# A change to a kernel

A Trainium2 kernel in raw Bass. Each change is traced through the code before it is run; then its result is given, and at the end why.

## The inputs

From the reference program:

~~~python
D_MODEL = 2048
BATCH = 1
SEQ = 256
DEPTH = 2
HEAD_DIM = 128
MLA_HEADS = 4
MLA_Q_LORA = 512
MLA_KV_LORA = 256
MLA_NOPE = 128
MLA_ROPE = 64
MLA_V = 128
FOX_HEADS = 4
NSA_HEADS = 8
NSA_KV_GROUPS = 2
NSA_GQA = NSA_HEADS // NSA_KV_GROUPS
NSA_CMP_LEN = 32
NSA_CMP_STRIDE = 16
NSA_CMP_HIDDEN = 512
NSA_SLC_BLOCK = 64
NSA_TOPK = 16
NSA_WINDOW = 512
NSA_SLC_Q_BLOCK = 64
W_MLA = MLA_HEADS * MLA_V
W_FOX = FOX_HEADS * HEAD_DIM
W_NSA = NSA_HEADS * HEAD_DIM
D_MIX = W_MLA + W_FOX + W_NSA
NSA_KV = NSA_KV_GROUPS * HEAD_DIM
IN_SPLITS = (MLA_Q_LORA, MLA_KV_LORA, MLA_ROPE,
             W_FOX, W_FOX, W_FOX, FOX_HEADS,
             W_NSA, NSA_KV, NSA_KV, NSA_KV, NSA_KV, NSA_KV, NSA_KV, 3 * NSA_HEADS)
IN_COLS = sum(IN_SPLITS)
Q_BLOCK = 128
ROPE_THETA = 500000.0
PARTIAL_ROT = HEAD_DIM // 4
D_FF = 4 * D_MODEL
MAX_POS_OFFSET = 1024
EPS = 1e-6
NEG = -1e30
BIG = 1e30
kernel_name = 'hybrid_mla_fox_nsa_block'
f32 = jnp.float32
~~~

The reference program's inputs, by name, type and shape:

~~~text
x: float32 [1, 256, 2048]
c: float32 [1, 2048]
positions: int32 [1, 256]
ada_w: float32 [2, 2048, 12288]
ada_b: float32 [2, 12288]
norm_mix: float32 [2, 2048]
norm_mlp: float32 [2, 2048]
w_in: float32 [2, 2048, 4956]
fox_b_f: float32 [2, 4]
mla_q_norm: float32 [2, 512]
mla_w_uq: float32 [2, 512, 768]
mla_kv_norm: float32 [2, 256]
mla_w_ukv: float32 [2, 256, 1024]
nsa_pos_k: float32 [2, 32, 128]
nsa_pos_v: float32 [2, 32, 128]
nsa_cmp_k_w1: float32 [2, 4096, 512]
nsa_cmp_k_w2: float32 [2, 512, 128]
nsa_cmp_v_w1: float32 [2, 4096, 512]
nsa_cmp_v_w2: float32 [2, 512, 128]
out_norm: float32 [2, 2048]
w_out: float32 [2, 2048, 2048]
mlp_w1: float32 [2, 2048, 8192]
mlp_w2: float32 [2, 8192, 2048]
final_norm: float32 [2048]
~~~

## The kernel

This version passes the check below. Parts that the changes do not touch are left out, as marked.

~~~python
import numpy as np
from contextlib import ExitStack
import concourse.bass as bass
from concourse import mybir
F32 = mybir.dt.float32
F32R = mybir.dt.float32r
I32 = mybir.dt.int32
ALU = mybir.AluOpType
ACT = mybir.ActivationFunctionType
AX = mybir.AxisListType
P = 128
D = 2048
SEQ = 256
LAYERS = 2
KT = D // P
FF = 4 * D
EPS = 1e-6
NEG = -1e30
MLA_SCALE = (128 + 64) ** -0.5
HEAD_SCALE = 128 ** -0.5
THETA = 500000.0
TWO_PI = 2 * np.pi
CHUNKS = {
# ... lines 24 to 31 left out
ORDER = []
# ... lines 33 to 42 left out
CLUSTER = 2
CLUSTER_LAST = {}
# ... lines 45 to 49 left out
FRONT = len(ORDER)
assert FRONT == 158 and ORDER.count("cw1") == 32, FRONT
OUT_KT = [0, 2, 8, 10, 12, 14, 4, 6]
OUT_SPLIT = {0: "omla0", 2: "omla1", 4: "ofox0", 6: "ofox1", 8: "onsa0", 10: "onsa1", 12: "onsa2", 14: "onsa3"}
SUPERS = 4
MLP_LEN = SUPERS * 64
LAYER = FRONT + MLP_LEN
RING, RAW = 4, 7
ALL = LAYERS * LAYER
def mlp_order():
    out = []
    for b in range(4):
        for ch in range(3):
            out += [(0, ch)] * 2
    out += [(0, ch) for ch in range(3, 8) for p in range(8)]
    return out + [(s, ch) for s in range(1, SUPERS) for ch in range(8) for p in range(8)]
PIECES = []
# ... lines 67 to 72 left out
SPLIT_PIECES = [Q for Q, (l, chunk, p) in enumerate(PIECES) if chunk != "cw1"]
LO_NO = {Q: i for i, Q in enumerate(SPLIT_PIECES)}
def acc_of(chunk):
    return CHUNKS[chunk][3] if type(chunk) is str else (8 * chunk[0] + chunk[1] + 1) % 3
LAST_PIECE, ACC_USE = {}, {}
# ... lines 78 to 83 left out
UNITS = [("mla", h) for h in range(4)] + [("slc", 7), ("win", 7)] + \
        [("slc", 0), ("slc", 1), ("slc", 2), ("win", 0), ("win", 1), ("win", 2)] + \
        [("slc", h) for h in range(3, 7)] + [("win", h) for h in range(3, 7)] + [("fox", h) for h in range(4)]
NU = len(UNITS)
UNIT_NO = {u: i for i, u in enumerate(UNITS)}
SLOTS = [0, 1, 2, 3, 4, 5, None, None] + list(range(6, 20)) + [None, None] + list(range(20, 24)) + [None, None]
SLOT_AT = [62, 65, 68, 71, 74, 77, 80, 83] + [95, 97, 99, 101, 103, 105, 109, 110, 112, 113, 114, 115, 117, 118] + \
          [120, 121] + [128, 129, 131, 133, 135, 137]
assert len(SLOTS) == len(SLOT_AT)
NQ_T = {0: "nqa0", 1: "nqa0", 2: "nqa1", 3: "nqb0", 4: "nqb0", 5: "nqb1", 6: "nqb1", 7: "nq7"}
PE_PRE, PE_POST, SIDE = {}, {}, {}
T_NO, T_BANK = {}, {}
ADA_BLOCKS = []
def side(Q, step, prio):
    SIDE.setdefault(Q, []).append((prio, len(SIDE[Q]), step))
def t_step(l, at, name, side_at, bank=0, prio=2, pre=False):
    (PE_PRE if pre else PE_POST).setdefault(at, []).append(("T", l, name))
    T_BANK[l, name] = bank
    side(side_at, ("T", l, name), prio)
def spread(n, first, last, skip=()):
    at = [q for q in range(first, last + 1) if q not in skip]
    return [at[(i * len(at)) // n] for i in range(n)]
def ada_block(l, kind, b, at):
    block = len(ADA_BLOCKS)
    ADA_BLOCKS.append((l, kind, b))
    for i, q in enumerate(at):
        if q is not None:
            side(q, ("ada", 16 * block + i), 5)
    return block
# ... lines 113 to 131 left out
for l in range(LAYERS):
    F = l * LAYER
    M = F + FRONT
# ... lines 135 to 175 left out
    for part in range(3):
        PE_POST.setdefault(F + 109 + part, []).append(("csc", l, part))
    def block_at(la, kind, b, first, last, name):
        at = spread(16, first, last, cw1_at)
        ada_block(la, kind, b, at)
        if name:
            if name in ("adaM1", "adaM2") or kind in "GH":
                steps.append((at[-1] - F, name))
            else:
                steps.append((at[-1] - F, name + "a"))
                steps.append((at[-1] - F + (3 if kind == "M" or b == 0 else 1), name + "b"))
    if l == 0:
        block_at(0, "M", 0, 22, 53, "adaM0")
        block_at(0, "G", 0, 58, 85, "rowG0")
        block_at(0, "G", 1, 91, 113, "rowG1")
        block_at(0, "M", 1, 115, 130, "adaM1")
        block_at(0, "M", 2, 132, 147, "adaM2")
    else:
        block_at(1, "G", 0, F + 4, F + 30, "rowG0")
        block_at(1, "G", 1, F + 40, F + 105, "rowG1")
        block_at(1, "H", 0, F + 118, F + 142, "rowH0")
    steps = [s for i, s in sorted(enumerate(steps), key=lambda e: (e[1][0], e[0]))]
    for q, name in steps:
        t_step(l, F + q, name, F + q + 3)
    for s, q in enumerate(SLOT_AT):
        PE_POST.setdefault(F + q, []).append(("slot", l, s))
        side(F + q + 3, ("slot", l, s), 3)
        side(F + q + 4, ("exp", l, s), 1)
    side(F + 86, ("rms", l, "omla"), 4)
    side(F + 125, ("rms", l, "onsa"), 4)
    side(F + 126, ("decay", l), 4)
    side(F + 141, ("rms", l, "ofox"), 4)
    side(F + 40, ("cw2", l), 4)
    for b, q in ((0, 66 if l == 0 else 20), (1, 106)):
        side(F + q, ("gate_bias", l, "G", b), 5)
    for b, q in ((0, 89 if l == 0 else 34), (1, 117)):
        side(F + q, ("gate_out", l, "G", b), 5)
        side(F + 124 + b, ("gate_in", l, "G", b), 5)
    for b, q in ((0, 8 if l == 0 else -14), (1, 10)):
        side(M + q, ("gate_bias", l, "H", b), 5)
    for j, q in enumerate((148, 150, 152)):
        side(F + q, ("resid", l, f"wo{j}", j), 0)
        side(F + q + 1, ("square", l, "n2", j), 1)
    border(M, l, "wo3", l, "n2")
    for b in range(1, 4):
        t_step(l, M + 6 * b - 5, f"n2_{2 * b}", M + 6 * b - 2, 0)
        t_step(l, M + 6 * b - 4, f"n2_{2 * b + 1}", M + 6 * b - 1, 1)
    side(M + 6, ("fill", l, "n2", 2), 0)
# ... lines 224 to 248 left out
    for la, kind, b, first, last, name in blocks:
# ... lines 250 to 272 left out
BORDERS = [FRONT, LAYER, LAYER + FRONT, ALL]
HALF_NO = {(0, "wo3"): 1, (0, (SUPERS - 1, 7)): 2, (1, "wo3"): 3, (1, (SUPERS - 1, 7)): 4}
PACKS = 2
T_COUNT = [PACKS, 0]
# ... lines 277 to 280 left out
PE_POST = moved
for Q in range(ALL):
    for kind, l, name in PE_PRE.get(Q, []) + PE_POST.get(Q, []):
# ... lines 284 to 288 left out
SPLIT_KINDS = ("n1_", "n2_", "cq0", "cq1", "ckv0", "ofox", "omla", "onsa", "u0_", "u1_", "u2_", "u3_")
SPLIT_NO, X_NO, RESIDUALS = {}, {}, 0
# ... lines 291 to 306 left out
DVE_ORDER = [("ada", n) for n in range(16)] + DVE_ORDER
assert [n for k, n in DVE_ORDER if k == "ada"] == list(range(16 * len(ADA_BLOCKS))), "tiles out of order"
TILES = 16 * len(ADA_BLOCKS)
FIRST_RING = 8
FIRST_TILES = 64
BLOCK_NO = {b: i for i, b in enumerate(ADA_BLOCKS)}
def ada_of(l, name):
    if name[:4] == "next":
        return BLOCK_NO[1, name[4], int(name[5])]
    return BLOCK_NO[l, name[3], int(name[4])]
COLUMNS_NO = {}
for la, kind, b in ADA_BLOCKS:
    if kind in "AM":
        COLUMNS_NO[la, "1" if kind == "A" else "2", b] = len(COLUMNS_NO) + 1
ADA_LAST = {}
# ... lines 322 to 325 left out
DVE_AT = {e: i for i, e in enumerate(DVE_ORDER)}
LOADS = []
# ... lines 328 to 330 left out
IN_RING = [e for e in DVE_ORDER if e[0] == "lo" and e[1] in LO_NO or e[0] == "ada" and e[1] >= FIRST_TILES]
RING_NO = {e: i for i, e in enumerate(IN_RING)}
# ... lines 333 to 346 left out
Y_SLOT, Y_NO, Y_BEFORE = {}, {}, {}
# ... lines 348 to 361 left out
Y_LAST_T = {"cq": "cq1", "ckv": "kr", "kc": "kcT", "vc": "ks", "uq0": "uq0r", "uq1": "uq1r", "vs": "kw", "kv0": "k0",
            "kv1": "k1", "nqa": "nqa1", "nqb": "nqb1", "fq": "fq1", "fk": "fk1"}
Y_LAST_SPLIT = {"cq": "cq1", "ckv": "ckv0"}
# ... lines 365 to 369 left out
GATES = [("G", 0), ("G", 1), ("H", 0), ("H", 1)]
RMS = [(0, "n1", None)]
# ... lines 372 to 374 left out
GAINS = 54
G_MIX, G_MLP, G_OUT, G_Q, G_KV = 0, 16, 32, 48, 52
def trunk(nc, x, c, positions, inv_freq, ada_w, ada_b, norm_mix, norm_mlp, w_in, fox_b_f, mla_q_norm, mla_w_uq,
          mla_kv_norm, mla_w_ukv, nsa_pos_k, nsa_pos_v, cmp_k_w1, cmp_k_w2, cmp_v_w1, cmp_v_w2,
          out_norm, w_out, mlp_w1, mlp_w2, final_norm, out):
    with ExitStack() as ctx:
        def sb(name, shape, dt=F32):
            return ctx.enter_context(nc.sbuf_tensor(name, shape, dt))
        def sem(name):
            return ctx.enter_context(nc.semaphore(name))
        X = sb("X", [P, 2, D])
# ... lines 386 to 404 left out
        halves = sb("halves", [P, 2])
        fbias = sb("fbias", [P, LAYERS, 4])
        cmask = sb("cmask", [P, 2, 16])
        any_ok = sb("any_ok", [P, 2])
        Rsel = sb("Rsel", [32, P])
        I2 = sb("I2", [P, 32])
        bmask = sb("bmask", [P, 8])
        small = sb("small", [P, 176])
        ss, ms, rstd, mhalf = small[:, 0:2], small[:, 2:4], small[:, 4:6], small[:, 6:8]
        pos_f = small[:, 8:10]
        nmax = small[:, 16:24].rearrange("p (u b) -> p u b", u=4)
        psums = small[:, 24:32].rearrange("p (u b) -> p u b", u=4)
        fac = small[:, 32:34]
        lf = small[:, 40:48].rearrange("p (m h) -> p m h", m=2)
        lfa = small[:, 48:56].rearrange("p (m h) -> p m h", m=2)
        lfb = small[:, 56:64].rearrange("p (m h) -> p m h", m=2)
        gates = small[:, 64:112].rearrange("p (m h r) -> p m h r", m=2, h=8)
        cmx, csum = small[:, 112:128], small[:, 128:144]
        ss4 = small[:, 144:152].rearrange("p (m j) -> p m j", m=2)
        asum = small[:, 164:172]
        lf8 = small[:, 112:128].rearrange("p (m r) -> p m r", m=2)
        SS = {name: small[:, 152 + 2 * i:154 + 2 * i] for i, name in enumerate(("cq", "ckv", "omla", "onsa", "ofox"))}
        def area(at, n):
            return arena[:, at:at + n]
        MQ, O_MLA = area(0, 1024).rearrange("p (h t) -> p h t", h=4), area(0, 1024).rearrange("p (h m n) -> p h m n", h=4, m=2)
        MQR, MKR = (area(at, 512).rearrange("p (a t) -> p a t", a=2) for at in (1024, 5888))
# ... lines 431 to 433 left out
        MK = area(1792, 1024).rearrange("p (h t) -> p h t", h=4)
        hpre, hid = area(1792, 512), area(2304, 128).rearrange("p (j r) -> p j r", j=4)
        hx, ht, kcmp = area(2432, 128), area(2560, 128), area(2688, 32)
        FK = area(1792, 1024).rearrange("p (h t) -> p h t", h=4)
        MV = area(2816, 1024).rearrange("p (m n) -> p m n", m=2)
        VBD = area(2816, 1024).rearrange("p (h n) -> p h n", h=8)
        FV = area(2816, 1024).rearrange("p (m n) -> p m n", m=2)
        GTM = area(1792, 2048)
        KS, KW = (area(3840 + 512 * i, 512).rearrange("p (g t) -> p g t", g=2) for i in range(2))
        VS, VW = (area(4864 + 512 * i, 512).rearrange("p (m n) -> p m n", m=2) for i in range(2))
        junk_o = [area(3840, 1024), area(4864, 1024)]
        decay_k = [area(4352 + 1024 * (hh // 2) + 256 * (hh % 2), 256) for hh in range(4)]
        NQ = area(5888, 2048).rearrange("p (h t) -> p h t", h=8)
        GTA, FNB = area(5888, 2048), area(5888, 2048)
        blk = [area(at, 1024).rearrange("p (l r) -> p l r", l=32) for at in (6400, 7936)]
        ONSA = area(7936, 2048).rearrange("p (h m n) -> p h m n", h=8, m=2)
        ONSA_T = area(7936, 2048).rearrange("p (h t) -> p h t", h=8)
# ... lines 451 to 453 left out
        FQ, O_FOX = area(11520, 1024).rearrange("p (h t) -> p h t", h=4), area(11520, 1024).rearrange("p (h m n) -> p h m n", h=4, m=2)
# ... lines 455 to 458 left out
        pair = ctx.enter_context(nc.psum_tensor("pair", [P, 2, 512], F32))
        acc = [ctx.enter_context(nc.psum_tensor(f"acc{i}", [P, 2, 512], F32)) for i in range(2)] + [pair]
        bank_S = pair[:, 0, :].rearrange("p (a t) -> p a t", a=4)
        bank_PT = pair[:, 1, :].rearrange("p (a t) -> p a t", a=4)
        bank_T = ctx.enter_context(nc.psum_tensor("bank_T", [P, 2, SEQ], F32))
        bank_O = ctx.enter_context(nc.psum_tensor("bank_O", [P, 2, SEQ], F32))
        BANKS = [bank_T, bank_O]
        FLAT = [b[:, :, :].rearrange("p a t -> p (a t)") for b in BANKS]
        packed, c_landed, loaded, consts, x_landed = sem("packed"), sem("c_landed"), sem("loaded"), sem("consts"), sem("x_landed")
        raw_landed = [sem(f"raw_landed{i}") for i in range(RAW)]
        cw1_landed = [sem(f"cw1_landed{i}") for i in range(CW1_RING)]
        hi_done, lo_done, piece_used = sem("hi_done"), sem("lo_done"), sem("piece_used")
        acc_free = [sem(f"acc_free{i}") for i in range(3)]
        first_landed = [sem(f"first_landed{i}") for i in range(FIRST_RING)]
        ada_used = sem("ada_used")
        t_full, t_free = [sem("t_full"), sem("o_full")], [sem("t_free"), sem("o_free")]
        y_full = [sem("y_full0"), sem("y_full1")]
        v_hi, split_done, first_pair = sem("v_hi"), sem("split_done"), sem("first_pair")
        x_done, x_squared = sem("x_done"), sem("x_squared")
        sumsq, meansq, rstd_done = sem("sumsq"), sem("meansq"), sem("rstd_done")
        s_scores, s_max, s_exp = sem("s_scores"), sem("s_max"), sem("s_exp")
        s_pt, s_ptev, s_pv, s_oev = sem("s_pt"), sem("s_ptev"), sem("s_pv"), sem("s_oev")
        fz, fe, fl, fmin, decay_done = sem("fz"), sem("fe"), sem("fl"), sem("fmin"), sem("decay_done")
        gate_in, gate_e = sem("gate_in"), sem("gate_e")
        gelu_in, gelu_t, hid_done, hpre_done = sem("gelu_in"), sem("gelu_t"), sem("hid_done"), sem("hpre_done")
        cmp_x, cmp_e, cmp_p = sem("cmp_x"), sem("cmp_e"), sem("cmp_p")
        cw2_landed, fn_landed = sem("cw2_landed"), sem("fn_landed")
        gate_bias = {k: sem(f"gate_bias{k[0]}{k[1]}") for k in GATES}
        gate_sent = {k: sem(f"gate_sent{k[0]}{k[1]}") for k in GATES}
        gate_landed = {k: sem(f"gate_landed{k[0]}{k[1]}") for k in GATES}
        gate_rows = nc.dram_tensor("gate_rows", (LAYERS * 2, D), F32, kind="Internal").ap()
        o_ready, out_act, out_dve, stored = sem("o_ready"), sem("out_act"), sem("out_dve"), sem("stored")
        half_done, gain_done = sem("half_done"), sem("gain_done")
        dve_own, pool_own, tri_done = sem("dve_own"), sem("pool_own"), sem("tri_done")
# ... lines 493 to 497 left out
        def t_no(l, name):
            return T_NO[l, name]
        def t_is_free(l, name):
            return t_free[T_BANK[l, name]], T_NO[l, name] + 1
        def t_is_full(l, name):
            return t_full[T_BANK[l, name]], T_NO[l, name] + 1
        def chunk_done(l, chunk):
            return LAST_PIECE[l, chunk] + 1
        def acc_out(l, chunk):
            return acc_free[acc_of(chunk)], ACC_USE[l, chunk] + 1
        def split_value(l, name):
            return SPLIT_NO[l, name] + 1
        def y_value(l, name):
            return y_full[Y_SLOT[l, name]], Y_NO[l, name] + 1
        def y_slot(l, name):
            return ybuf[:, Y_SLOT[l, name]]
        def y_half(l, name, t):
            return ybuf[:, Y_SLOT[l, name], :, 256 * t:256 * t + 256]
        def rms_no(l, name, m=None):
            return RMS.index((l, name, m))
        def sums_no(l, name):
            return 10 * l + 2 * ("cq", "ckv", "omla", "onsa", "ofox").index(name) + 2
        def quarter(l, name):
            m = "ab".index(name[3])
            return ybuf[:, Y_SLOT[l, f"{name[:2]}y0{name[3]}"], m, :].rearrange("p (k t) -> p k t", k=4)
        def gains(l, at, n):
            return gcols[:, l * GAINS + at:l * GAINS + at + n]
        def unit(l, u):
            return l * NU + u + 1
        def free_y(eng, l, name):
            before = Y_BEFORE[l, name]
            if before is not None and before[0] == l and before[1] in Y_LAST_T:
                eng.wait_ge(*t_is_full(l, Y_LAST_T[before[1]]))
                if before[1] in Y_LAST_SPLIT:
                    eng.wait_ge(split_done, split_value(l, Y_LAST_SPLIT[before[1]]))
# ... lines 533 to 535 left out
            def slot_free(what, n):
                i = RING_NO[what, n]
                if i >= RAW:
                    before, k = IN_RING[i - RAW]
                    if before == "ada":
                        sp.wait_ge(ada_used, k + 1)
                    else:
                        sp.wait_ge(lo_done, LO_NO[k] + 1)
                return i % RAW
# ... lines 545 to 599 left out
        def _(pool):
            n = 0
            gp = nc.gpsimd
            def link(ins):
                nonlocal n
                n += 1
                ins.then_inc(pool_own, 1)
                pool.wait_ge(pool_own, n)
            def select(out_, fill, base, pattern, mult, op=ALU.is_ge):
                link(gp.affine_select(out=out_, in_=out_, compare_op=op, fill=fill, base=base, pattern=pattern,
                                      channel_multiplier=mult))
# ... lines 611 to 647 left out
        def _(act):
# ... lines 649 to 652 left out
            act.wait_ge(t_free[0], 1)
            a.activation(silu_c[:], gcols[:, LAYERS * GAINS:], ACT.Exp, scale=-1.0).then_inc(silu_e, 1)
            for l in range(LAYERS):
                o = l * GAINS
# ... lines 657 to 663 left out
            def hi(Q, n):
                i, at = RING_NO["lo", Q], LO_NO[Q]
                act.wait_ge(raw_landed[i % RAW], 16 * (i // RAW + 1))
                if at >= RING:
                    act.wait_ge(piece_used, SPLIT_PIECES[at - RING] + 1)
                a.activation(w_hi[:, at % RING, :, 0:n], w_raw[:, i % RAW, :, 0:n], ACT.Copy).then_inc(hi_done, 1)
            def x_squares(k, j, halves=(0, 1)):
                if k:
                    act.wait_ge(x_squared, 8 * k + 2 * j + halves[0])
                for m in halves:
                    a.activation(junk[m], X[:, m, 512 * j:512 * j + 512], ACT.Square, accum_out=ss4[:, m, j:j + 1]
                                 ).then_inc(x_squared, 1)
            def squares(l, name, srcs, junks):
                for m in range(2):
                    if junks[0] is junks[1] and m:
                        act.wait_ge(sumsq, sums_no(l, name) - 1)
                    a.activation(junks[m], srcs[m], ACT.Square, accum_out=SS[name][:, m:m + 1]).then_inc(sumsq, 1)
            def split_hi(l, name, v, dst, scales, shifts=None):
                bank, free = T_BANK[l, name], t_free[T_BANK[l, name]]
                act.wait_ge(*t_is_full(l, name))
                for k in range(2):
                    if shifts is None:
                        ins = a.activation(v[:, k, :], BANKS[bank][:, k, :], ACT.Copy, scale=scales[:, k:k + 1])
                    else:
                        ins = a.activation(v[:, k, :], BANKS[bank][:, k, :], ACT.Identity, scale=scales[:, k:k + 1],
                                           bias=shifts[:, k:k + 1])
                ins.then_inc(free, 1)
                act.wait_ge(*t_is_free(l, name))
                a.activation(dst, v, ACT.Copy).then_inc(v_hi, 1)
            def split_hi_quarter(l, name):
                nonlocal pairs
# ... lines 695 to 700 left out
                for half in range(2):
# ... lines 702 to 704 left out
                    if half:
                        ins.then_inc(free, 1)
                        act.wait_ge(*t_is_free(l, name))
                    else:
                        ins.then_inc(first_pair, 1)
                        pairs += 1
                        act.wait_ge(first_pair, pairs)
                    a.activation(hT_hi[:, 2 * half:2 * half + 2, P * m:P * m + P], v[:, 2 * half:2 * half + 2, :], ACT.Copy
                                 ).then_inc(v_hi, 1)
            def turn_out(l, name, dst, n, scale=1.0):
                act.wait_ge(*t_is_full(l, name))
                a.activation(dst, FLAT[0][:, 0:n], ACT.Copy, scale=scale).then_inc(t_free[0], 1)
            def flat(ap):
                return ap.rearrange("p a t -> p (a t)")
            def t_out(l, name):
# ... lines 720 to 767 left out
                elif name in ("hid0", "hid1"):
                    j = int(name[-1])
                    act.wait_ge(gelu_in, l * 2 + j + 1)
                    a.activation(ht, ht, ACT.Tanh, scale=float(np.sqrt(2 / np.pi))).then_inc(gelu_t, 1)
                elif name == "csc":
                    act.wait_ge(cmp_x, l + 1)
# ... lines 774 to 776 left out
                elif name[0] == "u" and name[2] == "_":
# ... lines 778 to 781 left out
                    act.wait_ge(*t_is_free(l, name))
                    a.activation(uT_hi[:, 2 * t:2 * t + 2, :], v, ACT.Copy).then_inc(v_hi, 1)
            def relu(l, s, j):
                act.wait_ge(piece_used, chunk_done(l, (s, j)))
                if j == 0 and s:
                    act.wait_ge(x_done, X_NO[l, (s - 1, 7)])
                if j >= 2:
                    act.wait_ge(split_done, split_value(l, f"u{s}_{2 * j - 3}"))
                a.activation(y_slot(l, (s, j)), acc[acc_of((s, j))][:, :, :], ACT.Relu
                             ).then_inc(y_full[Y_SLOT[l, (s, j)]], 1)
                act.wait_ge(*y_value(l, (s, j)))
                act.sem_inc(acc_free[acc_of((s, j))], 1)
            def slot(l, s):
                b = SLOTS[s - 1] if s >= 1 else None
                if b is not None:
                    act.wait_ge(s_pt, unit(l, b))
                    a.activation(PTb[:, b % 2, :], bank_PT[:, 0:3, :].rearrange("p a t -> p (a t)"), ACT.Copy
                                 ).then_inc(s_ptev, 1)
            def exps(l, s):
                u = SLOTS[s]
                if u is not None:
                    act.wait_ge(s_max, unit(l, u))
                    a.activation(Pb[:, u % 2, 0:128], bank_S[:, 0, :], ACT.Exp, bias=nmax[:, u % 4, 0:1],
                                 accum_out=psums[:, u % 4, 0:1])
                    a.activation(Pb[:, u % 2, 128:384], bank_S[:, 1:3, :].rearrange("p a t -> p (a t)"), ACT.Exp,
                                 bias=nmax[:, u % 4, 1:2], accum_out=psums[:, u % 4, 1:2]).then_inc(s_exp, 1)
            def evac(l, name):
                a_ = acc[acc_of(name)]
                if name == "fv":
                    act.wait_ge(*t_is_full(l, "co3"))
                    act.wait_ge(piece_used, chunk_done(l, name))
                    a.activation(FV, a_[:, :, :], ACT.Copy).then_inc(acc_free[acc_of(name)], 1)
                elif name in ("cq", "ckv", "kc", "vc", "nqb"):
                    n = CHUNKS[name][2]
                    y = y_slot(l, name)
                    free_y(act, l, name)
                    act.wait_ge(piece_used, chunk_done(l, name))
                    a.activation(y[:, :, 0:n], a_[:, :, 0:n], ACT.Copy).then_inc(acc_free[acc_of(name)], 1)
                    if name in ("cq", "ckv"):
                        width = 512 if name == "cq" else 256
# ... lines 822 to 831 left out
                elif name in ("kv0", "kv1"):
# ... lines 833 to 837 left out
                    a.activation(MV[:, :, 256 * j:256 * j + 256].rearrange("p m (h d) -> p m h d", h=2),
                                 src[:, :, :, 128:256], ACT.Copy).then_inc(y_full[Y_SLOT[l, name]], 1)
                    act.wait_ge(*y_value(l, name))
                    act.sem_inc(acc_free[acc_of(name)], 1)
                elif name == "vs":
# ... lines 843 to 845 left out
                    a.activation(VS, a_[:, :, 0:256], ACT.Copy)
                    a.activation(y[:, :, 0:256], a_[:, :, 256:512], ACT.Copy).then_inc(acc_free[acc_of(name)], 1)
                elif name in ("fq", "fk"):
                    y = y_slot(l, name)
                    free_y(act, l, name)
                    act.wait_ge(piece_used, chunk_done(l, name))
                    a.activation(y, a_[:, :, :], ACT.Copy).then_inc(y_full[Y_SLOT[l, name]], 1)
                    act.wait_ge(*y_value(l, name))
                    act.sem_inc(acc_free[acc_of(name)], 1)
            def rms(l, name):
                last = {"omla": ("mla", 3), "onsa": ("win", 6), "ofox": ("fox", 3)}[name]
                act.wait_ge(s_oev, unit(l, UNIT_NO[last]))
                if name == "onsa":
                    act.wait_ge(*t_is_free(l, "co3"))
# ... lines 860 to 869 left out
            def hidden(l, j):
                act.wait_ge(piece_used, cw1_done(l, j))
                if j:
                    act.wait_ge(*t_is_full(l, "hid0"))
                    a.activation(hpre, acc[1][:, 1, :], ACT.Copy).then_inc(acc_free[1], 1)
                else:
                    a.activation(hpre, acc[1][:, 0, :], ACT.Copy).then_inc(hpre_done, 1)
            def cw1_done(l, j):
                at = [Q for Q in range(l * LAYER, l * LAYER + FRONT) if PIECES[Q][1] == "cw1"]
                return at[16 * j + 15] + 1
            def bias_gate(l, kind, b):
                if kind == "H":
                    act.wait_ge(s_pv, unit(l, UNIT_NO["fox", 3]))
                at = (2 if kind == "G" else 5) * D + 1024 * b
                for t in range(4):
                    act.dma_start(gate_sum[kind, b][32 * t:32 * t + 32],
                                  ada_b[l:l + 1, at + 256 * t:at + 256 * t + 256].broadcast_to([32, 256])
                                  ).then_inc(gate_bias[kind, b], 16)
            def gate_row(l, kind, b):
                return gate_rows[2 * l + (kind == "H"), 1024 * b:1024 * b + 1024]
            def send_gate(l, kind, b):
                act.wait_ge(*t_is_free(l, f"row{kind}{b}"))
                act.dma_start(gate_row(l, kind, b).rearrange("(t n) -> t n", t=4), gate_sum[kind, b][0:P:32, :]
                              ).then_inc(gate_sent[kind, b], 16)
            def fetch_gate(l, kind, b):
                act.wait_ge(gate_sent[kind, b], 16 * l + 16)
                if kind == "G":
                    act.wait_ge(s_scores, unit(l, UNIT_NO["win", 6]))
                else:
                    act.wait_ge(s_pv, unit(l, UNIT_NO["fox", 3]))
                to = (GTA if kind == "G" else GTM)[:, 1024 * b:1024 * b + 1024]
                row = gate_row(l, kind, b).rearrange("(a n) -> a n", a=1)
                act.dma_start(to, row.broadcast_to([P, 1024])).then_inc(gate_landed[kind, b], 16)
            def fill_first(j):
                free_y(act, 0, f"n1y{j}")
                act.wait_ge(rstd_done, rms_no(0, "n1") + 1)
                y = y_slot(0, f"n1y{j}")
                for m in range(2):
                    ins = a.activation(y[:, m, :], X[:, m, 512 * j:512 * j + 512], ACT.Copy, scale=rstd[:, m:m + 1])
                ins.then_inc(y_full[Y_SLOT[0, f"n1y{j}"]], 1)
            def result(m):
                act.wait_ge(rstd_done, rms_no(LAYERS, "n1", m) + 1)
                act.wait_ge(gain_done, 2)
                for j in range(2):
                    xs = X[:, m, 512 * j:512 * j + 512]
                    a.activation(xs, xs, ACT.Copy, scale=rstd[:, m:m + 1]).then_inc(out_act, 1)
            def after(Q):
                for step in SIDE.get(Q, []):
# ... lines 918 to 926 left out
                    elif kind == "gates":
                        act.wait_ge(gate_in, l + 1)
                        a.activation(gates[:, :, :, :], gates[:, :, :, :], ACT.Exp, scale=-1.0).then_inc(gate_e, 1)
                    elif kind == "forget":
                        act.wait_ge(fz, l + 1)
                        a.activation(lfb, lfb, ACT.Exp, scale=-1.0).then_inc(fe, 1)
                        act.wait_ge(fe, 2 * l + 1)
                        a.activation(lfb, lfb, ACT.Ln, bias=1.0).then_inc(fe, 1)
# ... lines 935 to 988 left out
        def _(dve):
            v = nc.vector
            own = 0
            heads_out = 0
            def link(ins):
                nonlocal own
                own += 1
                ins.then_inc(dve_own, 1)
                dve.wait_ge(dve_own, own)
            def bc(ap, axis, n):
                ap = ap.unsqueeze(axis)
                shape = list(ap.shape)
                shape[axis] = n
                return ap.broadcast_to(shape)
# ... lines 1003 to 1008 left out
            def columns():
                dve.wait_ge(t_full[0], 2)
                n = LAYERS * GAINS
                v.tensor_copy(gcols[:, 0:n], FLAT[0][:, 0:n])
                v.tensor_copy(bcols[:, :, :].rearrange("p l c -> p (l c)"), FLAT[0][:, n:n + 192])
                v.tensor_copy(posT[:].rearrange("p l k s -> p (l k s)"), FLAT[0][:, n + 192:n + 192 + P]
                              ).then_inc(t_free[0], 1)
            def angles():
# ... lines 1017 to 1024 left out
                MAGIC = 1.5 * 2 ** 23
# ... lines 1026 to 1085 left out
            def mean_square(l, name, width, sums):
                v.tensor_scalar(ms, sums, 1.0 / width, EPS, ALU.mult, ALU.add).then_inc(meansq, 1)
                dve.wait_ge(rstd_done, rms_no(l, name) + 1)
            def norm(l, name, m=None):
                k = 2 * l + (name == "n2")
                dve.wait_ge(x_squared, 8 * k + (7 if m == 0 else 8))
                cols = slice(0, 2) if m is None else slice(m, m + 1)
                link(v.tensor_reduce(ss[:, cols], ss4[:, cols, :], AX.X, ALU.add))
                v.tensor_scalar(ms[:, cols], ss[:, cols], 1.0 / D, EPS, ALU.mult, ALU.add).then_inc(meansq, 1)
                if k:
                    dve.wait_ge(rstd_done, rms_no(l, name, m) + 1)
            def gain(j):
                dve.wait_ge(x_squared, 16 * LAYERS + 2 * j + 2)
                if j == 0:
                    dve.wait_ge(fn_landed, 16)
                xs = X[:, :, 512 * j:512 * j + 512]
                v.tensor_tensor(xs, xs, bc(FNB[:, 512 * j:512 * j + 512], 1, 2), ALU.mult).then_inc(gain_done, 1)
            def result(m):
                dve.wait_ge(gain_done, 3)
                xs = X[:, m, 1024:1536]
                v.tensor_scalar(xs, xs, rstd[:, m:m + 1], None, ALU.mult).then_inc(out_dve, 1)
                xs = X[:, m, 1536:2048]
                v.scalar_tensor_tensor(xs, xs, rstd[:, m:m + 1], FNB[:, 1536:2048], ALU.mult, ALU.mult
                                       ).then_inc(out_dve, 1)
            def fill(l, which, j, half=None):
                name = f"{which}y{j}" + ("" if half is None else "ab"[half])
                free_y(dve, l, name)
                y = y_slot(l, name)
                for m in range(2) if half is None else (half,):
                    ins = v.tensor_scalar(y[:, m, :], X[:, m, 512 * j:512 * j + 512], rstd[:, m:m + 1], None, ALU.mult)
                ins.then_inc(y_full[Y_SLOT[l, name]], 1)
            def lo(Q, n):
                at = LO_NO[Q]
                dve.wait_ge(hi_done, at + 1)
                v.tensor_tensor(w_lo[:, at % RING, :, 0:n], w_raw[:, RING_NO["lo", Q] % RAW, :, 0:n],
                                w_hi[:, at % RING, :, 0:n].bitcast(F32), ALU.subtract).then_inc(lo_done, 1)
            def rope(x1, x2, cs_, sn_, ta, tb):
                v.tensor_tensor(ta, x1, sn_, ALU.mult)
                v.tensor_tensor(tb, x2, sn_, ALU.mult)
                v.tensor_tensor(x1, x1, cs_, ALU.mult)
                link(v.tensor_tensor(x2, x2, cs_, ALU.mult))
                v.tensor_tensor(x1, x1, tb, ALU.subtract)
                return v.tensor_tensor(x2, x2, ta, ALU.add)
            def rope_heads(y, col, heads):
                hv = y[:, :, col:col + 128 * heads].rearrange("p m (h d) -> p m h d", h=heads)
                n = 2 * heads * 16
                ta = rope_a[:, 0:n].rearrange("p (m h f) -> p m h f", m=2, h=heads)
                tb = rope_b[:, 0:n].rearrange("p (m h f) -> p m h f", m=2, h=heads)
                cs_, sn_ = bc(cos[:, :, 0:32:2], 2, heads), bc(sin[:, :, 0:32:2], 2, heads)
                return rope(hv[:, :, :, 0:16], hv[:, :, :, 16:32], cs_, sn_, ta, tb)
            def scaled(l, name, width):
                y = y_slot(l, name)
                dve.wait_ge(sumsq, sums_no(l, name))
                mean_square(l, name, width, SS[name])
                for m in range(2):
                    last = v.tensor_scalar(y[:, m, 0:width], y[:, m, 0:width], rstd[:, m:m + 1], None, ALU.mult)
                return last
            def evac(l, name):
# ... lines 1144 to 1185 left out
                if name == "nqa":
                    v.tensor_copy(y[:, :, 0:384], a_[:, :, 4:388])
                    v.tensor_tensor(lfa, a_[:, :, 0:4], bc(fbias[:, l, :], 1, 2), ALU.add).then_inc(done, 1)
                    dve.wait_ge(*acc_out(l, name))
                    v.tensor_scalar(lf, lfa, -1.0, None, ALU.mult)
# ... lines 1191 to 1193 left out
                elif name == "vw":
                    v.tensor_copy(VW, a_[:, :, 0:256])
                    v.tensor_copy(gates.rearrange("p m h r -> p m (h r)"), a_[:, :, 256:280]).then_inc(done, 1)
                    dve.wait_ge(*acc_out(l, name))
                    dve.sem_inc(gate_in, 1)
            def residual(l, chunk, j, m=None):
# ... lines 1200 to 1204 left out
                if n > 1:
                    dve.wait_ge(x_done, n - 1)
                dve.wait_ge(gate_landed["G" if type(chunk) is str else "H", j // 2], 16 * l + 16)
                if m == 0:
                    dve.wait_ge(half_done, HALF_NO[l, chunk])
# ... lines 1210 to 1219 left out
                else:
                    ins.then_inc(free, 1)
                    dve.wait_ge(*acc_out(l, chunk))
                v.tensor_tensor(xs, xs, tmp, ALU.add).then_inc(x_done, 1)
            def split(l, name, v_, dst_lo, hi_src):
                dve.wait_ge(v_hi, split_value(l, name))
                v.tensor_tensor(dst_lo, v_, hi_src.bitcast(F32), ALU.subtract).then_inc(split_done, 1)
            def t_out(l, name):
# ... lines 1228 to 1232 left out
                elif name in ("kcT", "vcT"):
# ... lines 1234 to 1237 left out
                    for half in range(2):
                        src = bank_T[:, :, 16 * half:16 * half + 240].rearrange("p g (n s) -> p s g n", s=16)
                        pe_ = posT[:, l, j, 16 * half:16 * half + 16]
                        for gi in range(2):
                            ins = v.tensor_tensor(b4[:, 16 * half:16 * half + 16, gi, 0:15], src[:, :, gi, :],
                                                  bc(pe_, 2, 15), ALU.add)
                    ins.then_inc(t_free[0], 1)
                elif name[:4] in ("ofox", "omla", "onsa"):
                    j = int(name[-1])
# ... lines 1247 to 1260 left out
                elif name[:3] == "row":
                    stage = gate_sum[name[3], int(name[4])]
                    dve.wait_ge(*t_is_full(l, name))
                    dve.wait_ge(gate_bias[name[3], int(name[4])], 64 * l + 64)
                    v.tensor_tensor(stage, stage, FLAT[0][:, 0:256], ALU.add).then_inc(t_free[0], 1)
                elif name == "cum":
                    dve.wait_ge(*t_is_full(l, name))
# ... lines 1268 to 1290 left out
                elif name == "csc":
# ... lines 1292 to 1294 left out
                    v.tensor_tensor(c4, FLAT[0][:, 0:256].rearrange("p (m h n) -> p m h n", m=2, h=8),
                                    bc(cmask[:], 2, 8), ALU.add).then_inc(t_free[0], 1)
                    dve.wait_ge(*t_is_free(l, name))
                    link(v.tensor_reduce(cmx, c3, AX.X, ALU.max))
# ... lines 1299 to 1306 left out
                elif name[:2] == "co":
                    j = int(name[2:])
                    m, half = j // 2, j % 2
                    dve.wait_ge(s_oev, heads_out)
                    dve.wait_ge(*t_is_full(l, name))
                    o = ONSA[:, 4 * half:4 * half + 4, m, :]
                    v.tensor_tensor(o, o, FLAT[0].rearrange("p (h n) -> p h n", h=4), ALU.add).then_inc(t_free[0], 1)
                elif name[0] == "u" and name[2] == "_":
                    s, t = int(name[1]), int(name[3:])
# ... lines 1316 to 1318 left out
            def decay(l):
                for h in range(4):
                    v.tensor_scalar(decay_k[h], cum, ident[:, 4 + h:5 + h], ident[:, h:h + 1], ALU.mult, ALU.add)
                v.tensor_scalar(cum, cum, halves[:, 0:1], halves[:, 1:2], ALU.mult, ALU.add).then_inc(decay_done, 1)
            def norm_o(l, name):
                o, width = {"ofox": (O_FOX, 512), "omla": (O_MLA, 512), "onsa": (ONSA, 1024)}[name]
                dve.wait_ge(sumsq, sums_no(l, name))
                mean_square(l, name, width, SS[name])
                for m in range(2):
                    ins = v.tensor_scalar(o[:, :, m, :], o[:, :, m, :], rstd[:, m:m + 1], None, ALU.mult)
                ins.then_inc(o_ready, 1)
            def slot(l, s):
                nonlocal heads_out
                e = SLOTS[s - 2] if s >= 2 else None
                if e is not None:
                    kind, h = UNITS[e]
                    dve.wait_ge(s_pv, unit(l, e))
                    link(v.reciprocal(fac, psums[:, e % 4, :]))
                    if kind in ("slc", "win"):
                        link(v.tensor_tensor(fac, fac, gates[:, :, h, 1 if kind == "slc" else 2], ALU.mult))
                    o = {"fox": O_FOX, "mla": O_MLA, "slc": ONSA, "win": ONSA}[kind]
                    if (kind, h) == ("slc", 4):
                        dve.wait_ge(gate_sent["G", 0], 16 * l + 16)
                    for m in range(2):
                        if kind == "win":
                            ins = v.scalar_tensor_tensor(o[:, h, m, :], bank_O[:, m, 0:128], fac[:, m:m + 1],
                                                         o[:, h, m, :], ALU.mult, ALU.add)
                        else:
                            ins = v.tensor_scalar(o[:, h, m, :], bank_O[:, m, 0:128], fac[:, m:m + 1], None, ALU.mult)
                    ins.then_inc(s_oev, 1)
                    heads_out += 1
                u = SLOTS[s]
                if u is not None:
                    dve.wait_ge(s_scores, unit(l, u))
                    link(v.tensor_tensor(bank_S[:, 0:3:2, :], bank_S[:, 0:3:2, :], bc(causal[:], 1, 2), ALU.add))
                    v.tensor_reduce(nmax[:, u % 4, 0:1], bank_S[:, 0, :], AX.X, ALU.max, negate=True)
                    v.tensor_reduce(nmax[:, u % 4, 1:2], bank_S[:, 1:3, :].rearrange("p a t -> p (a t)"), AX.X,
                                    ALU.max, negate=True).then_inc(s_max, 1)
            def after(Q):
                for step in SIDE.get(Q, []):
                    kind, l = step[0], step[1]
                    if kind == "T":
# ... lines 1361 to 1407 left out
        def _(pe):
# ... lines 1409 to 1419 left out
            def t_begin(l, name):
                bank, n = T_BANK[l, name], T_NO[l, name]
                if n:
                    pe.wait_ge(t_free[bank], n)
                return BANKS[bank], FLAT[bank], t_full[bank]
            def turn(l, name, blocks, ready):
                bank, flat_, full = t_begin(l, name)
                pe.wait_ge(*ready)
                for k, halves in enumerate(blocks):
                    for m in range(2):
                        mm = pe.transpose(bank[:, k, P * m:P * m + P], halves[m], ident[:])
                mm.then_inc(full, 1)
            def from_y(l, name, cols):
                y = y_slot(l, name)
                return [[y[:, m, c0:c0 + P] for m in range(2)] for c0 in cols]
            Y_SOURCE = {"nqa0": ("nqa", (0, 128)), "nqa1": ("nqa", (256,)), "fq0": ("fq", (0, 128)),
# ... lines 1436 to 1514 left out
            def compressed_scores(l, part):
                bank, flat_, full = t_begin(l, "csc") if part == 0 else (bank_T, FLAT[0], t_full[0])
                if part == 0:
                    pe.wait_ge(t_free[0], t_no(l, "nqb1") + 1)
                for h in ((0, 1, 2), (3, 4, 5), (6, 7))[part]:
                    for m in range(2):
                        o = 128 * m + 16 * h
                        mm = pe.matmul(flat_[:, o:o + 16], NQ[:, h, P * m:P * m + P],
                                       kcmp[:, 16 * (h // 4):16 * (h // 4) + 16], start=True, stop=True)
                if part == 2:
                    mm.then_inc(full, 1)
# ... lines 1526 to 1610 left out
            def probs_t(l, u):
                pe.wait_ge(s_exp, unit(l, u))
                if u:
                    pe.wait_ge(s_ptev, unit(l, u - 1))
                for k in range(3):
                    mm = pe.transpose(bank_PT[:, k, :], Pb[:, u % 2, P * k:P * k + P], ident[:])
                mm.then_inc(s_pt, 1)
            def values(l, u):
                kind, h = UNITS[u]
                pe.wait_ge(s_ptev, unit(l, u))
                if u:
                    pe.wait_ge(s_oev, unit(l, u - 1))
                pe.wait_ge(*acc_out(l, {"slc": "vs", "win": "vw", "fox": "fv", "mla": f"kv{h // 2}"}[kind]))
                V, c0 = {"fox": (FV, P * h), "mla": (MV, P * h), "slc": (VS, P * (h // 4)), "win": (VW, P * (h // 4))}[kind]
                v0, v1 = V[:, 0, c0:c0 + P], V[:, 1, c0:c0 + P]
                pt = PTb[:, u % 2, :]
                pe.matmul(bank_O[:, 0, 0:P], pt[:, 0:P], v0, start=True, stop=True)
                pe.matmul(bank_O[:, 1, 0:P], pt[:, P:2 * P], v0, start=True, stop=False)
                pe.matmul(bank_O[:, 1, 0:P], pt[:, 2 * P:3 * P], v1, start=False, stop=True).then_inc(s_pv, 1)
            def slot(l, s):
                if s >= 2 and SLOTS[s - 2] is not None:
                    values(l, SLOTS[s - 2])
                if SLOTS[s] is not None:
                    scores(l, SLOTS[s])
                if s >= 1 and SLOTS[s - 1] is not None:
                    probs_t(l, SLOTS[s - 1])
            def then(Q):
                for kind, l, what in PE_POST.get(Q, []):
                    if kind == "csc":
                        compressed_scores(l, what)
                    elif kind == "T" and what != "csc":
                        t_in(l, what)
                    elif kind == "slot":
                        slot(l, what)
# ... lines 1645 to 1664 left out
_INS = ["x", "c", "positions", "inv_freq", "ada_w", "ada_b", "norm_mix", "norm_mlp", "w_in", "fox_b_f", "mla_q_norm",
        "mla_w_uq", "mla_kv_norm", "mla_w_ukv", "nsa_pos_k", "nsa_pos_v", "nsa_cmp_k_w1", "nsa_cmp_k_w2",
        "nsa_cmp_v_w1", "nsa_cmp_v_w2", "out_norm", "w_out", "mlp_w1", "mlp_w2", "final_norm"]
def kernel(**inputs):
# ... lines 1669 to 1673 left out
    for name in _INS:
        a = freq if name == "inv_freq" else np.ascontiguousarray(inputs[name])
        arrays[f"in_{name}"] = a
        args.append(nc.dram_tensor(f"in_{name}", a.shape, mybir.dt.from_np(a.dtype), kind="ExternalInput").ap())
    args.append(nc.dram_tensor("result", (1, SEQ, D), F32, kind="ExternalOutput").ap())
# ... lines 1679 to 1682 left out
~~~

## The check

Each version is built for the chip and then run in the instruction-level simulator with its race detector on. The run must end, and the outputs must be finite and agree with the reference within bounds. A version can fail by a data race, a semaphore race, a deadlock, NaN or inf, wrong values, a read of memory that it has not written, or a refusal by the build. The simulator fills memory that was never written with NaN and refuses most reads of bytes that still belong to an earlier tile.

## Change 1, to the kernel above

~~~diff
--- before.py
+++ after.py
@@ -186,10 +186,10 @@
                 steps.append((at[-1] - F + (3 if kind == "M" or b == 0 else 1), name + "b"))
     if l == 0:
         block_at(0, "M", 0, 22, 53, "adaM0")
-        block_at(0, "G", 0, 58, 85, "rowG0")
-        block_at(0, "G", 1, 91, 113, "rowG1")
-        block_at(0, "M", 1, 115, 130, "adaM1")
-        block_at(0, "M", 2, 132, 147, "adaM2")
+        block_at(0, "G", 0, 66, 95, "rowG0")
+        block_at(0, "G", 1, 97, 115, "rowG1")
+        block_at(0, "M", 1, 117, 131, "adaM1")
+        block_at(0, "M", 2, 133, 147, "adaM2")
     else:
         block_at(1, "G", 0, F + 4, F + 30, "rowG0")
         block_at(1, "G", 1, F + 40, F + 105, "rowG1")
@@ -208,7 +208,7 @@
     side(F + 40, ("cw2", l), 4)
     for b, q in ((0, 66 if l == 0 else 20), (1, 106)):
         side(F + q, ("gate_bias", l, "G", b), 5)
-    for b, q in ((0, 89 if l == 0 else 34), (1, 117)):
+    for b, q in ((0, 99 if l == 0 else 34), (1, 119)):
         side(F + q, ("gate_out", l, "G", b), 5)
         side(F + 124 + b, ("gate_in", l, "G", b), 5)
     for b, q in ((0, 8 if l == 0 else -14), (1, 10)):
@@ -414,7 +414,7 @@
         pos_f = small[:, 8:10]
         nmax = small[:, 16:24].rearrange("p (u b) -> p u b", u=4)
         psums = small[:, 24:32].rearrange("p (u b) -> p u b", u=4)
-        fac = small[:, 32:34]
+        fac = [small[:, 32:34], small[:, 172:174]]
         lf = small[:, 40:48].rearrange("p (m h) -> p m h", m=2)
         lfa = small[:, 48:56].rearrange("p (m h) -> p m h", m=2)
         lfb = small[:, 56:64].rearrange("p (m h) -> p m h", m=2)
@@ -477,7 +477,7 @@
         x_done, x_squared = sem("x_done"), sem("x_squared")
         sumsq, meansq, rstd_done = sem("sumsq"), sem("meansq"), sem("rstd_done")
         s_scores, s_max, s_exp = sem("s_scores"), sem("s_max"), sem("s_exp")
-        s_pt, s_ptev, s_pv, s_oev = sem("s_pt"), sem("s_ptev"), sem("s_pv"), sem("s_oev")
+        s_fac, s_pt, s_ptev, s_pv, s_oev = sem("s_fac"), sem("s_pt"), sem("s_ptev"), sem("s_pv"), sem("s_oev")
         fz, fe, fl, fmin, decay_done = sem("fz"), sem("fe"), sem("fl"), sem("fmin"), sem("decay_done")
         gate_in, gate_e = sem("gate_in"), sem("gate_e")
         gelu_in, gelu_t, hid_done, hpre_done = sem("gelu_in"), sem("gelu_t"), sem("hid_done"), sem("hpre_done")
@@ -797,6 +797,16 @@
                     act.wait_ge(s_pt, unit(l, b))
                     a.activation(PTb[:, b % 2, :], bank_PT[:, 0:3, :].rearrange("p a t -> p (a t)"), ACT.Copy
                                  ).then_inc(s_ptev, 1)
+                e = SLOTS[s - 2] if s >= 2 else None
+                if e is not None and UNITS[e][0] != "win":
+                    kind, h = UNITS[e]
+                    act.wait_ge(s_fac, unit(l, e))
+                    o = {"fox": O_FOX, "mla": O_MLA, "slc": ONSA}[kind]
+                    if (kind, h) == ("slc", 4):
+                        act.wait_ge(gate_sent["G", 0], 16 * l + 16)
+                    for m in range(2):
+                        ins = a.activation(o[:, h, m, :], bank_O[:, m, 0:128], ACT.Copy, scale=fac[e % 2][:, m:m + 1])
+                    ins.then_inc(s_oev, 1)
             def exps(l, s):
                 u = SLOTS[s]
                 if u is not None:
@@ -1333,19 +1343,20 @@
                 if e is not None:
                     kind, h = UNITS[e]
                     dve.wait_ge(s_pv, unit(l, e))
-                    link(v.reciprocal(fac, psums[:, e % 4, :]))
+                    f = fac[e % 2]
+                    if e >= 2:
+                        dve.wait_ge(s_oev, unit(l, e - 2))
+                    ins = v.reciprocal(f, psums[:, e % 4, :])
                     if kind in ("slc", "win"):
-                        link(v.tensor_tensor(fac, fac, gates[:, :, h, 1 if kind == "slc" else 2], ALU.mult))
-                    o = {"fox": O_FOX, "mla": O_MLA, "slc": ONSA, "win": ONSA}[kind]
-                    if (kind, h) == ("slc", 4):
-                        dve.wait_ge(gate_sent["G", 0], 16 * l + 16)
-                    for m in range(2):
-                        if kind == "win":
-                            ins = v.scalar_tensor_tensor(o[:, h, m, :], bank_O[:, m, 0:128], fac[:, m:m + 1],
-                                                         o[:, h, m, :], ALU.mult, ALU.add)
-                        else:
-                            ins = v.tensor_scalar(o[:, h, m, :], bank_O[:, m, 0:128], fac[:, m:m + 1], None, ALU.mult)
-                    ins.then_inc(s_oev, 1)
+                        link(ins)
+                        ins = v.tensor_tensor(f, f, gates[:, :, h, 1 if kind == "slc" else 2], ALU.mult)
+                    ins.then_inc(s_fac, 1)
+                    if kind == "win":
+                        dve.wait_ge(s_fac, unit(l, e))
+                        for m in range(2):
+                            ins = v.scalar_tensor_tensor(ONSA[:, h, m, :], bank_O[:, m, 0:128], f[:, m:m + 1],
+                                                         ONSA[:, h, m, :], ALU.mult, ALU.add)
+                        ins.then_inc(s_oev, 1)
                     heads_out += 1
                 u = SLOTS[s]
                 if u is not None:
~~~

### Trace

1. Hunks in order.
 - Layer-0 ada blocks: G0 58..85 becomes 66..95, G1 91..113 becomes 97..115, M1 115..130 becomes 117..131, M2 132..147 becomes 133..147.
 - `gate_out`: G0 of layer 0 moves from 89 to 99, and G1 of both layers from 117 to 119.
 - `fac` becomes two buffers, `small[:, 32:34]` and `small[:, 172:174]`.
 - New semaphore `s_fac`.
 - ACT `slot` gains the evacuation of `bank_O` for mla, slc and fox units, with `s_oev`; the `gate_sent` wait moves there.
 - DVE `slot` computes the factor, signals `s_fac`, and evacuates only win units.

2. Schedule overlap. The assert wants ada tiles in DVE order. Blocks end at 95, 115, 131 and 147 at the latest, and the next start at 97, 117 and 133, so none interleave. `spread` with fewer than 16 places, such as 117..131 (15 places), repeats an index but stays monotone: the last is `at[225//16]` = `at[14]` = 131. `block_at` passes no `None`. The assert holds as far as these blocks go.

3. Does a row T step fall among the three `csc` parts at 109, 110 and 111, which share `bank_T` between one `t_begin` and one `then_inc(full, 1)`? Block G1 has 19 places less any cw1 positions. With 19 the last index is 285//16 = 17, position 114; with fewer it tends to 115. G0 ends by 95. Neither lies in 109..111. The `moved` pass is left out and its shift is not guessed.

4. Gate timing. The rowG0 T step is at most 95, its side step 98, and `send_gate` is at 99, after `act.wait_ge(*t_is_free(l, f"row{kind}{b}"))`. For G1: 115, 118, 119. Fetches at 124 and 125 wait `gate_sent`. `bias_gate` at 66 and 106 precedes the row additions, which wait `64 * l + 64`. DMA completion is taken only from full counts of 16 per transfer.

5. Does the longer life of the G0 staging meet an ONSA write? ONSA evacuations between 89 and 99: units 4 and 5 (head 7) belong to slots 6 and 7 at sides 83 and 86; unit 6 (slc 0) is evacuated in slot 10, side 99+3 = 102. Unit 13 (slc 4) belongs to slot 17, `SLOT_AT[17]` = 113, side 116. ACT there executes `act.wait_ge(gate_sent["G", 0], 16 * l + 16)`, and ACT itself issued that DMA at 99 (or 34 in layer 1). The moved wait now sits with the engine that writes. The address of `gate_sum` is left out.

6. Columns of `small`. SS covers 152 to 161, `asum` 164 to 171, and the tile has 176. Columns 172:174 overlap no printed view; both factor columns are written by reciprocal before any read.

7. `s_fac` values. DVE increments once per unit in SLOTS order 0..23, so after unit e the count is `l*24+e+1`, which is `unit(l, e)`. First: unit 0 gives 1. Middle: unit 13 gives 14. Last: layer 1 unit 23 gives 48. For mla and fox the reciprocal carries the increment; for slc and win it is linked and the multiply carries it. The win path waits `s_fac` before using `f`, which closes the stale scalar hazard that the Trainium skill states for back-to-back Vector instructions.

8. `s_oev` now has two incrementing engines. Could a wait be met by the wrong increment? Take unit 5 (win 7, DVE) followed by unit 6 (slc 0, ACT). PE `values(6)` waits `s_oev >= unit(l, 5)`, then sets `s_pv`; DVE waits that, sets `s_fac`; ACT waits that, reads, increments. So increment 7 follows increment 6. From unit 11 (DVE) to 12 (ACT) and 19 to 20 the chain is the same; from 4 (ACT) to 5 (DVE) it runs through PE and `s_pv`. At layer 1 unit 0 there is no `if u` wait, but units 23 and 0 are both on ACT, a FIFO queue, and rms of ofox has already waited unit 23. Only one increment is ever pending.

9. Reuse of `fac`. Unit e overwrites the buffer of e-2 after `dve.wait_ge(s_oev, unit(l, e - 2))`. For e = 0 and 1 of layer 1 the last readers are units 22 and 23. Layer-0 `values(23)` waited unit 22, ordering the former through PE's `s_pv`; `values(1)` of layer 1 waits `unit(1, 0)` = 25, which needs 24 increments first.

10. `psums[:, e % 4]` is rewritten by ACT at unit e+4. Before that rewrite ACT waits in `exps` for `s_max` of unit e+4, which DVE increments after unit e's reciprocal, for win units too. Ordered.

11. PSUM access of `bank_O`. PE starts unit u only after `s_oev(u-1)`; ACT starts after `s_fac(u)`, and DVE touches the bank only for win units. So no two engines use that bank at once through these steps. ACT's `Copy` with a [P,1] scale column is already used in `split_hi` and `fill_first`, and reads FP32 PSUM, so it is legal.

12. Destinations. O_MLA lies on MQ and O_FOX on FQ: the PE read in `scores(h)` precedes `s_pv(h)`, and matmuls complete in order. ONSA heads 0 to 3 lie on `blk[1]`: its DVE writes and PE reads precede through `s_fac` and `s_pv`. Win h reads what ACT wrote for slc h; DVE's `s_pv` for the win unit follows `s_oev` of every earlier unit.

13. `co` steps: `dve.wait_ge(s_oev, heads_out)`. `heads_out` counts units handled in DVE order, and each increments `s_oev` on ACT or DVE. This used to be a self-wait and now orders ACT's slc writes before the addition. With units 0..16 done, the wait is 17, reached by DVE's unit 16.

14. Is there a cycle? ACT slot s waits `s_pt` (PE slot s), then `s_fac` (DVE slot s, first action after `s_pv`). PE slot s needs `s_ptev` and `s_oev` of slot s-1, both issued by ACT or DVE in slot s-1. Before slot s PE's `probs_t` needs `s_exp` from side step +4 of slot s-1, as before. In slot 17: `values(13)` needs `s_oev(12)`, ACT in slot 16. No cycle in these lines. ACT already waits DVE within a step (`gelu_in`, `cmp_x`). Parts of `after` and the `hi` lead are left out.

15. Density of ada tiles rises: 15 places hold 16 tiles, one doubled. Ring order follows DVE_ORDER, so slots match consumers; `slot_free` waits the consumer of item i-7. The slack cannot be computed from printed lines.

16. Weighing. No fault emerges. The riskiest new access is ACT's read of `bank_O` and write of ONSA, closed by `act.wait_ge(s_fac, unit(l, e))` together with PE's `pe.wait_ge(s_oev, unit(l, u - 1))`. Residual risk is a cycle or staging overlap in unseen lines. The forecast is a pass.

Verdict before the run: it passes the check (chance of passing: 77 in 100).

### Result

The version deadlocked.

~~~text
DeadlockException: Deadlock detected!
simulate(): machine quiescent with 14 timeline(s) still parked — deadlock:
  Core 0: ACT waits for DVE, DVE waits for ACT.
  Core 0: ACT is stuck at I-4997 (Activation, kernel.py:808): s_fac (Sem148) is 32 and must be >= 33. DVE I-9593 (TensorTensor, kernel.py:1352) would add 1, but comes 3 instructions after I-9588, where DVE is stuck; 15 more instructions would add to it.
  Core 0: DVE is stuck at I-9588 (TensorTensor, kernel.py:1275): gate_biasG1 (Sem170) is 64 and must be >= 128. ACT I-4999 (DMACopy, kernel.py:89
~~~

## Trying a fix

ACT waits for `s_fac` 33, which is `unit(1, 8)`, slc 2, whose evacuation is slot 12: `SLOT_AT[12]` 103, side 106, priority 3. DVE waits for `gate_biasG1` 128 = `64 * 1 + 64` in layer 1's `row` addition, ahead of that factor. ACT issues the missing DMAs in the `gate_bias` step at 106, priority 5, hence after the evacuation: a cycle. Its cut last entry is likely that DMACopy. The new `act.wait_ge(s_fac, unit(l, e))` set it off. A repair can issue the bias before that wait. Priority 2 at 106 does so; a wait on `s_pt` of win 0, unit 9, keeps the PE ordering that slot 12's copy gave the staging write. Layer 0's G1 row, the G0 rows and H have their bias earlier.

~~~diff
--- before.py
+++ after.py
@@ -208,5 +208,5 @@
     side(F + 40, ("cw2", l), 4)
     for b, q in ((0, 66 if l == 0 else 20), (1, 106)):
-        side(F + q, ("gate_bias", l, "G", b), 5)
+        side(F + q, ("gate_bias", l, "G", b), 2 if b else 5)
     for b, q in ((0, 99 if l == 0 else 34), (1, 119)):
         side(F + q, ("gate_out", l, "G", b), 5)
@@ -889,4 +889,6 @@
                 return at[16 * j + 15] + 1
             def bias_gate(l, kind, b):
+                if kind == "G" and b:
+                    act.wait_ge(s_pt, unit(l, UNIT_NO["win", 0]))
                 if kind == "H":
                     act.wait_ge(s_pv, unit(l, UNIT_NO["fox", 3]))
~~~

ACT now issues the four bias transfers before it waits for factor 33, so DVE can finish the row addition and reach slc 2's multiply. PE's transposes of unit 9 need only earlier slots, and ACT already waited for them before the bias in the passing kernel. The remaining risks are a left-out reader of the staging area that other steps at 106 ordered, and a later cycle or race in layer 1. Layer 0 ran through, so a pass is likely. Chance of passing: 83 in 100.

The patched version passed the check.

The run confirms the cycle gone and the outputs within bounds; the patched version was not run on a chip. Both hunks passed together, and the address of `gate_sum` is left out, so the `s_pt` wait's need is unproven. No part of the change is given up. "H have their bias earlier" is partly false: layer 1's H0 bias is at M - 14 = F + 144, and its row, if no `cw1` place intervenes, is there too. No evacuation follows F + 140. Layer 0's H rows are left out, so guessed.

## Why change 1 failed

Each queue waits in order, so a wait may not stand ahead of work that its own signal depends on; code and message give this rule. Before the change ACT's slot waited only for `s_pt`, a PE signal that the stalled row addition did not hold up, so ACT reached `bias_gate`. A chip would hang too: the Trainium skill's page on debugging hangs lists unsatisfiable semaphore waits as a usual cause.

The trace in hindsight. Step 4 went wrong. It says "`bias_gate` at 66 and 106 precedes the row additions, which wait `64 * l + 64`", but its figures 115 and 118 are layer 0's. Layer 1 has its own line, `block_at(1, "G", 1, F + 40, F + 105, "rowG1")`, which the diff shows only as an unchanged line. Its 66 places, less at most 32 `cw1` ones, leave the last index at least two before the end, so `t_step(l, F + q, name, F + q + 3)` puts the addition at F + 106 at the latest. The bias is at F + 106 too, and its priority 5 came after 2 and 3.

Step 14 then closed "No cycle in these lines" after following only the slot waits of ACT, PE and DVE. It did not ask which other DVE step stands ahead of the `s_fac` increment and what ACT work that step awaits. Its remark that ACT already waits for DVE at `gelu_in` and `cmp_x` closed nothing about the new wait.

Steps 6 and 7 hold on recount.

To carry over. When work moves to another engine and adds a wait between two in-order queues, list for every layer the steps on the signalling queue ahead of the new increment, and check that none waits, directly or through another queue, for something the waiting queue issues after its new wait.
